# A change to a kernel

A Trainium2 kernel in raw Bass. Each change is traced through the code before it is run; then its result is given, and at the end why.

## The inputs

From the reference program:

~~~python
D_MODEL = 1024
BATCH = 1
SEQ = 512
DEPTH = 1
D_MIX = D_MODEL
D_A = D_MIX // 2
D_B = D_MIX - D_A
N_HEADS_A = 8
HEAD_DIM_A = D_A // N_HEADS_A
N_GROUPS_B = 8
GROUP_DIM_B = D_B // N_GROUPS_B
CHUNK = 128
CONV_WIDTH = 31
D_IN = 2 * D_A + 2 * D_B
D_FF = -(-8 * D_MODEL // (3 * 256)) * 256
N_MOD = 6
EPS = 1e-6
DEPTH_2 = 2
HEAD_DIM = 64
FOX_HEADS = 8
NSA_HEADS = 8
NSA_KV_GROUPS = 2
NSA_GROUP_SIZE = NSA_HEADS // NSA_KV_GROUPS
CMP_BLOCK = 32
CMP_STRIDE = 16
SLC_BLOCK = 64
N_SELECT = 16
WINDOW = 512
Q_BLOCK = 128
POOL_WINDOWS = (2, 4, 8, 16)
POOL_GROUP = D_MODEL // len(POOL_WINDOWS)
FFN_HIDDEN = -(-8 * D_MODEL // (3 * 256)) * 256
RMS_EPS = 1e-6
NEG_INF = -1e30
BIG = 1e30
N_EVEN = (DEPTH_2 + 1) // 2
N_ODD = DEPTH_2 // 2
MIX_WIDTH = (FOX_HEADS + NSA_HEADS) * HEAD_DIM
KV_DIM = NSA_KV_GROUPS * HEAD_DIM
IN_COLS = sum(IN_SIZES)
_drawn_inputs = setup_inputs
def setup_inputs(seed=0):
    out = dict(first_inputs(seed))
    for name, value in second_inputs(seed + 1).items():
        if name != "x":
            out[name + "_2"] = value
    return out
def setup_inputs(seed=0):
    import zlib
    import numpy as np
    out = dict(_drawn_inputs(seed))
    spreads = {}
    factors = {'b_in': 4.644, 'a_ln_g': 4.483, 'a_ln_b': 8.0, 'b_conv_b': 4.27, 'b_gn_b': 6.684}
    for name, (base, spread) in spreads.items():
        noise = np.random.default_rng([zlib.crc32(name.encode()), seed]).standard_normal(out[name].shape)
        drawn = base * np.exp(spread * noise) if base else spread * noise
        out[name] = __import__('jax').numpy.asarray(drawn.astype(out[name].dtype))
    for name, factor in factors.items():
        out[name] = (out[name] * factor).astype(out[name].dtype)
    return out
~~~

## The kernel

This version passes the check below. Parts that the changes do not touch are left out, as marked.

~~~python
from contextlib import ExitStack
import numpy as np
import concourse.bass as bass
from concourse import mybir
F32 = mybir.dt.float32
F32R = mybir.dt.float32r
ALU = mybir.AluOpType
ACT = mybir.ActivationFunctionType
P = 128
S = 512
D = 1024
C = D // P
TC = S // P
DA = D // 2
CA = DA // P
HA = 8
GB = 8
TAPS = 31
FF = 2816
CF = FF // P
KH = CF // 2
NH = 8
DH = 64
# ... lines 24 to 33 stand in the diff
for _n, _w in _SIZES:
    COL[_n] = _at
    _at += _w
NVEC = _at
ADA_N = 8
ADA_A = 2 * C
ADA_B = (ADA_N - 4) * C
# ... lines 41 to 45 left out
ROUND, N0, O0 = {}, {}, {}
# ... lines 47 to 49 left out
    ROUND[_n], N0[_n], O0[_n] = _r, _b, _o
# ... lines 51 to 53 left out
def build_program(nc, xT, vec, ada_w, w_in, w_out, ffi, ffo, ln_rows, ws, bs, att_w, att_out, bf, pe, w1, w2,
                  pool_w, f2i, f2o, outT):
    ctx = ExitStack()
    with ctx:
        def sb(name, shape, dt=F32):
            return ctx.enter_context(nc.sbuf_tensor(name, shape, dt))
# ... lines 60 to 65 left out
        HH = sb("h_hi", [P, C, S], F32R)
        with ExitStack() as sub:
            HS = sub.enter_context(nc.sbuf_tensor("h_scratch", [P, C, S], F32))
        HL = sb("h_lo", [P, C, S], F32R)
        TMP = sb("tmp", [P, 2, S])
        TMP2 = sb("tmp2", [P, 2, S])
        VEC = sb("vec_sb", [P, NVEC])
        MOD = sb("mod", [P, 64])
# ... lines 74 to 78 left out
        STAT = sb("stat", [P, 16])
        NHALF = sb("nhalf", [P, 4])
        ACC = TMP2[:, 0, :]
        DG = TMP2[:, 1, :]
        LX, LA, LE, NG = TMP[0:NH, 0, :], TMP[0:NH, 1, :], TMP2[0:NH, 0, :], TMP2[0:3 * NH, 1, :]
        PS = [ctx.enter_context(nc.psum_tensor(f"bank{i}", [P, S], F32)) for i in range(2)]
        QB = ctx.enter_context(nc.psum_tensor("bank23", [P, 2, S], F32))
        TB = ctx.enter_context(nc.psum_tensor("bank45", [P, 2, S], F32))
# ... lines 87 to 93 stand in the diff
            U = lb("u_act", [P, CA, S])
            V = lb("v_act", [P, CA, S])
            Y = lb("y_pad", [P, CA, S + TAPS])
            SIG = lb("sig", [P, S])
            CV = lb("conv", [P, CA, S])
            VT = lb("v_tok", [P, TC, DA])
            LNR = lb("ln_rows_sb", [P, 2, DA])
            WS = lb("ws_sb", [P, HA, P])
            BS = lb("bs_sb", [P, CA, P])
            YA = V
# ... lines 104 to 106 left out
            BN = lb("bn", [P, TC, 6])
            MV = lb("mv", [P, TC, 2])
            R32 = lb("r32", [P, 3, 32])
            AAC = lb("ada_acc", [P, 2, D])
            YP = lb("y_shifted", [P, 2, 4, S + 4 * (QUADS - 1)])
            WC = lb("conv_w_tiles", [P, 2, 4 * QUADS, 32])
            D32 = lb("eye32", [P, 32])
            AWB = lb("ada_w", [P, 4, D])
            R8 = SIG[0:GB, :]
        with ExitStack() as life:
# ... lines 117 to 120 left out
            AH = lb2("ao_hi", [P, C, S], F32R)
            AL = lb2("ao_lo", [P, C, S], F32R)
# ... lines 123 to 125 left out
            PT = lb2("p_t", [P, 2, 2 * S])
            FQ = [lb2(f"fq{i}", [P, S]) for i in range(2)]
            FK = [lb2(f"fk{i}", [P, S]) for i in range(2)]
            NQ = [lb2(f"nq{i}", [P, S]) for i in range(2)]
            KS = lb2("k_slc", [P, S])
            KW = lb2("k_win", [P, S])
            VF = lb2("vf", [P, S])
            VST = lb2("v_slc_tok", [P, TC, P])
            VWT = lb2("v_win_tok", [P, TC, P])
            FVT = lb2("fv_tok", [P, TC, P])
# ... lines 136 to 140 left out
            MSK = lb2("mask", [P, S])
# ... lines 142 to 151 left out
            ALB = lb2("alibi", [P, 2, S])
# ... lines 153 to 174 left out
        ev = [sem(f"bank{i}_evacuated") for i in range(2)]
        raw_used = sem("raw_block_used")
        ld_ada = [sem(f"ada_block_loaded{i}") for i in range(4)]
        ada_used = sem("ada_block_added")
# ... lines 179 to 181 left out
        ada_sum = sem("ada_vector_summed")
        ld_x, ld_vec, ld_ln, ld_ws, ld_bs, ld_att = (sem(n) for n in (
            "x_loaded", "vec_loaded", "ln_loaded", "ws_loaded", "bs_loaded", "att_const_loaded"))
        const_ready, pool_chain, c_ready, mod_ready = (sem(n) for n in (
# ... lines 186 to 194 left out
        n_sq = sem("norm_squares")
# ... lines 196 to 215 left out
        nj, at = {}, [0] * 6
        for q, (k, *counts) in enumerate(kinds):
            nj[k] = Norm(q + 1, at, counts[2])
            at = [a + b for a, b in zip(at, counts)]
        def split_hi(n, par, s, kc, rnd, first=False):
            nc.scalar.wait_ge(ld[s], 16 * (rnd + 1))
            if not first:
                nc.scalar.wait_ge(mm, n - 1)
            nc.scalar.activation(WH[par][:, 0:kc * P], RAW[s][:, 0:kc * P], ACT.Copy).then_inc(whi, 1)
        def split_lo(n, par, s, kc):
            nc.vector.wait_ge(whi, n + 1)
            nc.vector.tensor_tensor(WL[par][:, 0:kc * P], RAW[s][:, 0:kc * P],
                                    WH[par][:, 0:kc * P].bitcast(F32), ALU.subtract).then_inc(wlo, 1)
# ... lines 229 to 259 left out
        def block(n, par, kc, hi, lo, k0, bank, start, stop, ready=None, between=None):
            pe_ = nc.tensor
            pe_.wait_ge(wlo, n + 1)
            for k in range(kc):
                if ready is not None:
                    pe_.wait_ge(n_lo, ready + k + 1)
                w_h, w_l = WH[par][:, k * P:(k + 1) * P], WL[par][:, k * P:(k + 1) * P]
                pe_.matmul(bank[:, :], w_h, hi[:, k0 + k, :], start=start and k == 0, stop=False)
                pe_.matmul(bank[:, :], w_h, lo[:, k0 + k, :], start=False, stop=False)
                last = pe_.matmul(bank[:, :], w_l, hi[:, k0 + k, :], start=False, stop=stop and k == kc - 1)
                if between is not None and k < kc - 1:
                    between(k)
            last.then_inc(mm, 1)
# ... lines 273 to 318 left out
        def pe_sum(nj_):
            nc.tensor.wait_ge(n_acc, nj_.acc_end)
            for i in range(TC):
                m = nc.tensor.matmul(NS[:, i:i + 1], ACC[:, i * P:(i + 1) * P], ONE[:, 0:1], start=True, stop=True)
            m.then_inc(n_used, 1)
        def pe_bcast(nj_, bank=None):
            nc.tensor.wait_ge(n_dg, nj_.count)
            nc.tensor.matmul((RB if bank is None else bank)[:, :], ONE[:, :], DG, start=True, stop=True).then_inc(n_rb, 1)
# ... lines 327 to 337 left out
        def dve_mean(nj_, width):
            nc.vector.wait_ge(n_used, nj_.used + 1)
            nc.vector.tensor_scalar(STAT[:, 0:4], NS[:, 0:4], 1.0 / width, EPS, ALU.mult, ALU.add).then_inc(n_ms, 1)
        def dve_diag(nj_, width, mean=True):
            if mean:
                dve_mean(nj_, width)
            diag(nj_, 4)
# ... lines 345 to 368 left out
        def sq_p1(k):
            return (U if k < CA else V)[:, k % CA, :]
        def sq_m(k):
            return M[:, k, :]
        def act_squares(nj_, K, src, ready, dst):
            for k in range(K):
                ready(k)
                nc.scalar.activation(dst(k), src(k), ACT.Square).then_inc(n_sq, 1)
# ... lines 377 to 383 left out
        def act_parts(nj_, K, k0=0, shift=None):
            for k in range(K):
# ... lines 386 to 388 left out
                else:
                    nc.scalar.activation(HH[:, k0 + k, :], TMP[:, k % 2, :], ACT.Identity,
                                         bias=shift(k)).then_inc(n_hi, 1)
# ... lines 392 to 411 left out
        def vcol(name, k):
            return VEC[:, COL[name] + k:COL[name] + k + 1]
# ... lines 414 to 455 left out
        def dve_add_normed(nj_, xs):
            nc.vector.wait_ge(n_rb, nj_.count)
            def add(k):
# ... lines 459 to 516 left out
        def dve_ffi_scaled(name, s, g, t, rq):
# ... lines 518 to 522 left out
            else:
                nc.vector.wait_ge(s["silu"], j + 1)
                nc.vector.wait_ge(wlo, N0[name] + 4 * g + t + 2)
                nc.vector.tensor_tensor(TMP2[:, t // 2, :], TMP[:, t // 2, :], PS[1][:, :],
                                        ALU.mult).then_inc(ev[1], 1)
                nc.vector.wait_ge(ev[1], O0[name] // 2 + j + 1)
                nc.vector.tensor_tensor(TMP2[:, t // 2, :], TMP2[:, t // 2, :], RQ, ALU.mult).then_inc(s["hid"], 1)
                nc.vector.wait_ge(s["hid_hi"], j + 1)
                nc.vector.tensor_tensor(FL[:, bass.ds(j, 1), :], TMP2[:, t // 2:t // 2 + 1, :],
                                        FH[:, bass.ds(j, 1), :].bitcast(F32), ALU.subtract).then_inc(s["hid_lo"], 1)
        def dve_ffi(name, s, g, t):
            j, o = 2 * g + t // 2, O0[name] // 2 + 2 * g + t // 2
            if t % 2 == 1:
                nc.vector.wait_ge(mm, N0[name] + 4 * g + t + 1)
                nc.vector.wait_ge(ev[0], o + 1)
                nc.vector.wait_ge(wlo, N0[name] + 4 * g + t + 2)
                nc.vector.tensor_tensor(TMP2[:, t // 2, :], TMP[:, t // 2, :], PS[1][:, :],
                                        ALU.mult).then_inc(ev[1], 1)
                nc.vector.wait_ge(s["hid_hi"], j + 1)
# ... lines 542 to 548 stand in the diff
            "vcf", "vct", "vctc", "vt", "vtc")}
        a6 = {k: sem("a6_" + k) for k in (
            "sel", "stg", "fvt", "fvc", "qk", "sc", "cs", "ex", "cm", "rc", "nm", "tr", "pt", "pv", "oh", "ol")}
        p10 = {k: sem("p10_" + k) for k in ("u", "z", "cs", "d", "e", "h", "in", "inv")}
# ... lines 553 to 561 left out
        def _(sp):
            sp.dma_start(VEC[:, :], vec).then_inc(ld_vec, 16)
            def load(s, src, width):
                sp.dma_start(RAW[s][:, 0:width], src).then_inc(ld[s], 16)
# ... lines 566 to 569 left out
            sp.dma_start(X[:, :, :], xT).then_inc(ld_x, 16)
            with sp.Fori(1, 4) as r:
                for s in range(4):
                    sp.wait_ge(raw_used, 4 * (r - 1) + s + 1)
                    load(s, ada_block(4 * r + s), D)
            def load_ada(i, src):
                sp.dma_start(AWB[:, i % 4, :], src).then_inc(ld_ada[i % 4], 16)
            for s in range(4):
                sp.wait_ge(raw_used, ADA_A - 3 + s)
                load(s, w_in[s], D)
# ... lines 580 to 599 stand in the diff
                    for h in range(HA):
                        half = h % 2
                        sp.dma_start(BS[64 * half:64 * half + 64, h // 2, :], bs[h:h + 1, :].to_broadcast([64, P])).then_inc(ld_bs, 16)
# ... lines 603 to 613 stand in the diff
                        sp.wait_ge(wlo, N0[name] + 4 * g + s - 3)
                        load(s, src[bass.ds(base + 4 * g + s, 1), :, :].rearrange("a p n -> (a p) n"), width)
            stream("ffi0", ffi, C * P)
            stream("ffo0", ffo, KH * P)
# ... lines 618 to 622 left out
            for s in range(4):
                sp.wait_ge(wlo, N0["ffi2"] - 3 + s)
                load(s, pool_w[s], 4 * P)
            for s in range(4):
                sp.wait_ge(raw_used, ADA_A + s + 1)
# ... lines 628 to 630 left out
            for k in range(C):
                sp.wait_ge(xs[4], k + 1)
# ... lines 633 to 635 left out
        def _(pool):
# ... lines 637 to 656 left out
            chain(pool.memset(Y[:, :, S + TAPS - 1:S + TAPS], 0.0))
            chain(pool.tensor_tensor(D32[:, :], IDN[:, 0:32], IDN[:, 32:64], ALU.add))
            for t in (2, 3):
                chain(pool.tensor_tensor(D32[:, :], D32[:, :], IDN[:, 32 * t:32 * t + 32], ALU.add))
            pool.memset(ONE[:, :], 1.0).then_inc(const_ready, 1)
            for b in range(2):
                pool.sem_inc(ev[b], 1)
            pool_sum(nj["n1"], C, sq_p1)
# ... lines 665 to 678 stand in the diff
                               pattern=[[0, HA], [1, P]], channel_multiplier=-1).then_inc(const_ready, 1)
            pool.wait_ge(j1["msv"], 1)
            pool.tensor_tensor(STAT[:, 12:16], STAT[:, 8:12], NHALF[:, :], ALU.pow).then_inc(j1["rsv"], 1)
            for q, sq in (("nb", lambda k: Y[:, k, 0:S]), ("na", sq_p1)):
                pool_sum(nj[q], CA, sq)
                pool_rsqrt(nj[q])
            pool_rsqrt(nj["n2"])
            pool.wait_ge(ada_sum, 6)
# ... lines 687 to 736 left out
            for r, q in (("r1", "q1"), ("r2", "q2")):
# ... lines 738 to 746 left out
                if q == "q2":
                    for k in range(C):
# ... lines 749 to 752 left out
                        pool.tensor_tensor(PTM[:, k % 2, :], PCS[:, k % 2, 16:], PCS[:, k % 2, 16 - w:16 - w + S],
                                           ALU.subtract).then_inc(p10["e"], 1)
# ... lines 755 to 758 left out
        def _(pe_):
            def ada_sums(j, bank, sem_, count):
                pe_.wait_ge(sem_, count)
                for k in range(C):
                    acc = (AAC[:, j % 2, :] if j < ADA_N - 2 else LACC[:, j - ADA_N + 2, :])[:, k * P:(k + 1) * P]
                    m = pe_.matmul(bank[:, C * j + k:C * j + k + 1], acc, ONE[:, 0:1],
                                   start=True, stop=True)
                m.then_inc(ada_sum, 1)
            pe_.wait_ge(const_ready, 1)
            pe_sum(nj["n1"])
# ... lines 769 to 781 stand in the diff
                            pe_.wait_ge(wlo, n + 1)
                        pe_.wait_ge(n_lo, ready + step + 1)
                        m = part(0, order[step], step)
                        if step == C - 1:
                            m.then_inc(mm, 1)
                    if step >= LAG:
                        if step == LAG:
                            pe_.wait_ge(ev[1], bank_count)
                            pe_.wait_ge(wlo, n + 2)
# ... lines 791 to 818 stand in the diff
                pe_.wait_ge(j1["rc"], 1)
                for i in range(TC):
                    m = pe_.transpose(NS[0:GB, i * P:(i + 1) * P], R32[:, 2, 8 * i:8 * i + 8], IDN[:, :])
                m.then_inc(j1["r8t"], 1)
            def group_scale(c):
# ... lines 824 to 835 stand in the diff
                        m = pe_.transpose((PS[2], PS[3], PS[4], PS[7])[i][:, c * P:(c + 1) * P],
                                          V[:, c, i * P:(i + 1) * P], IDN[:, :])
                    m.then_inc(j1["vt"], 1)
            def spatial(c):
                if c == 0:
                    pe_.wait_ge(const_ready, 2)
                    pe_.wait_ge(j1["ln"], TC)
                if c >= 2:
                    pe_.wait_ge(j1["ya1"], c - 1)
                for i in range(TC):
                    for h in range(2):
                        m = pe_.matmul(PS[2 + c % 2][64 * h:64 * h + 64, i * P:(i + 1) * P],
# ... lines 848 to 886 stand in the diff
            pe_phase("ffi0", HH, HL, nj["n2"].lo)
            for j in range(2):
                ada_sums(ADA_N - 2 + j, PS[5], late_used, C * (j + 1))
            pe_down("ffo0", ff[0]["hid_lo"])
            pe_sum(nj["nf"])
            pe_bcast(nj["nf"])
            pe_sum(nj["q0"])
            pe_bcast(nj["q0"])
            def lin(name, g, t, ready=None, between=None):
                pe_.wait_ge(ev[t % 2], O0[name] // 2 + 2 * g + t // 2)
# ... lines 897 to 900 left out
            pe_.wait_ge(ev[1], O0["att5"] // 2 + 1)
# ... lines 902 to 923 left out
            def lin_step(name, j, k, first=None, last=None):
                t, n = j % 2, N0[name] + j
                hi, lo = (AH, AL) if name == "att_out" else (HH, HL)
# ... lines 927 to 960 left out
            def qk(it, x):
# ... lines 962 to 977 left out
                else:
                    L = (i + 1) * P
# ... lines 980 to 989 left out
            def turn(it, x):
                kind, i = PAIRS[x]
                X_ = NP_ * it + x
# ... lines 993 to 1008 left out
            def pv(it, x):
                kind, i = PAIRS[x]
                X_ = NP_ * it + x
# ... lines 1012 to 1024 left out
                else:
                    vt = {"fox": FVT, "slc": VST, "win": VWT}[kind]
# ... lines 1027 to 1091 left out
            pe_sum(nj["r4"])
            pe_bcast(nj["r4"])
        @blk.scalar
        def _(act):
            act.wait_ge(ld_vec, 16)
            act.activation(CACT[:, :], VEC[:, COL["c"]:COL["c"] + C], ACT.Silu).then_inc(c_ready, 1)
            act.wait_ge(ld_x, 16)
            act_squares(nj["n1"], C, lambda k: X[:, k, :], lambda k: None, sq_p1)
# ... lines 1100 to 1134 stand in the diff
                if n < 8:
                    if n % 2 == 0:
                        act.activation(V[:, c, :], PS[0][:, :], ACT.Identity, bias=vcol("b_in", n)).then_inc(ev[0], 1)
                    else:
                        if c >= 1:
                            act.wait_ge(j1["y"], c)
                        act.activation(SIG[:, :], PS[1][:, :], ACT.Sigmoid, bias=vcol("b_in", n)).then_inc(ev[1], 1)
                elif n < 12:
                    if n == 8:
                        act.wait_ge(j1["y"], CA)
# ... lines 1145 to 1154 stand in the diff
                         lambda g, t: act_gated(nj["n2"], "w_out", 4 * g + t, t % 2, 2 * g + t // 2))
            act_parts(nj["n2"], C, shift=lambda k: MOD[:, 24 + k:25 + k])
            phase_splits("ffi0", act, act_step, lambda g, t: act_ffi("ffi0", ff[0], g, t))
            phase_splits("ffo0", act, act_step,
                         lambda g, t: act_gated(nj["nf"], "ffo0", 2 * g + t // 2, t // 2, g) if t % 2 else None)
            act_squares(nj["q0"], C, lambda k: X[:, k, :], lambda k: act.wait_ge(xs[0], k + 1), sq_m)
            act_parts(nj["q0"], C)
            def evac5(g, t):
                act.wait_ge(mm, N0["att5"] + 4 * g + t + 1)
                bank, b = PS[t % 2], t % 2
                if (g, t) == (0, 0):
                    act.wait_ge(ld_small, 16 * 3)
                    act.activation(LX, bank[0:NH, :], ACT.Identity, bias=BF[:, 0:1]).then_inc(ev[b], 1)
# ... lines 1168 to 1170 left out
                    act.activation(LA, LE, ACT.Ln, bias=1.0).then_inc(a5["lnx"], 1)
# ... lines 1172 to 1204 left out
            def att_block(j):
# ... lines 1206 to 1208 left out
                dst = (FQ[j // 4 % 2], FK[j // 4 % 2], VF, NQ[j // 4 % 2])[t]
                act.activation(dst[:, :], PS[t % 2][:, :], ACT.Copy, scale=(1.0, 0.125)[t in (0, 3)]).then_inc(ev[t % 2], 1)
            def take(it, x):
                kind, i = PAIRS[x]
                X_ = NP_ * it + x
# ... lines 1214 to 1217 left out
                dst = PT[0:rows, X_ % 2, :].rearrange("p (h s) -> p h s", h=2)
                act.activation(dst[:, :, 0:L], TB[0:rows, :, 0:L], ACT.Copy).then_inc(a6["pt"], 1)
            def exp(it, x):
                kind, i = PAIRS[x]
                X_ = NP_ * it + x
# ... lines 1223 to 1227 left out
                else:
                    L = (i + 1) * P
# ... lines 1230 to 1293 left out
        def _(dve):
# ... lines 1295 to 1310 left out
            dve.tensor_tensor(MOD[:, 0:16], PS[5][:, 0:16], VEC[:, COL["ada_b"]:COL["ada_b"] + 16], ALU.add).then_inc(mod_ready, 2)
            dve.wait_ge(mod_ready, 2)
# ... lines 1313 to 1315 left out
            gain(0, 8, "norm1").then_inc(mod_ready, 1)
            dve.wait_ge(mod_ready, 3)
            dve_parts(nj["n1"], C, lambda k: X[:, k, :], lambda k: GS[:, 0, k:k + 1], shift=lambda k: MOD[:, k:k + 1],
                      between=lambda k: split_lo(1, 1, 1, C) if k == 1 else None)
            def ada_add(i):
                j, k = divmod(i, C)
                dve.wait_ge(ld_ada[i % 4], 16 * (i // 4 + 1))
                if i:
                    dve.wait_ge(ada_used, i)
                if k == 0:
                    dve.wait_ge(ada_sum, j + 1)
                    dve.tensor_scalar(AAC[:, j % 2, :], AWB[:, i % 4, :], CACT[:, 0:1], None, ALU.mult).then_inc(ada_used, 1)
                else:
# ... lines 1329 to 1390 stand in the diff
            dve_parts(nj["nb"], CA, lambda k: CV[:, k, :], lambda k: vcol("on_b", k), k0=CA, bank=PS[4], between=mean_a)
# ... lines 1392 to 1407 stand in the diff
            dve_diag(nj["n2"], D, mean=False)
            dve.wait_ge(mod_ready, 7)
            dve_parts(nj["n2"], C, lambda k: X[:, k, :], lambda k: GS[:, 1, k:k + 1],
                      shift=lambda k: MOD[:, 24 + k:25 + k])
            dve.wait_ge(ada_sum, 6)
            dve.tensor_tensor(MOD[:, 40:48], PS[5][:, 40:48], VEC[:, COL["ada_b"] + 40:COL["ada_b"] + 48], ALU.add).then_inc(mod_ready, 1)
            phase_splits("ffi0", dve, dve_step, lambda g, t: dve_ffi("ffi0", ff[0], g, t))
            dve.wait_ge(ff[0]["hid_lo"], CF)
            dve.wait_ge(ada_sum, ADA_N)
            dve.tensor_tensor(MOD[:, 48:64], PS[5][:, 48:64], VEC[:, COL["ada_b"] + 48:COL["ada_b"] + 64], ALU.add).then_inc(mod_ready, 1)
            dve.wait_ge(mod_ready, 9)
            gain(2, 56, "normf").then_inc(mod_ready, 1)
            dve.wait_ge(mod_ready, 10)
# ... lines 1421 to 1488 left out
            def score(it, x):
                kind, i = PAIRS[x]
                X_ = NP_ * it + x
# ... lines 1492 to 1508 left out
                else:
                    L = (i + 1) * P
                    for half in range(2):
                        bias = MSK[:, S - L:S] if kind == "fox" else ALB[:, half, S - L:S]
# ... lines 1513 to 1515 left out
            def norm(it, x):
                kind, i = PAIRS[x]
                X_ = NP_ * it + x
# ... lines 1519 to 1539 left out
                else:
                    L = (i + 1) * P
# ... lines 1542 to 1593 left out
                dve.scalar_tensor_tensor(PUT[:, k, :], X[:, k, :], vcol("norm_g2", 32 + k), RB2[:, :], ALU.mult,
                                         ALU.mult).then_inc(p10["u"], 1)
# ... lines 1596 to 1636 left out
def _cols(v):
    return v.reshape(-1, P).T
def _layout(a):
    w = a["w_in"][0]
    u, v, val, gate = (_blocks(w[:, i * DA:(i + 1) * DA]) for i in range(4))
    order = [x for c in range(CA) for x in (val[c:c + 1], gate[c:c + 1])] + [v, u]
    b = _cols(a["b_in"][0])
    bu, bv, bval, bgate = (b[:, 4 * i:4 * i + 4] for i in range(4))
# ... lines 1645 to 1650 stand in the diff
        _cols(a["out_norm_a_g"][0]), _cols(a["out_norm_b_g"][0]), _cols(a["norm_g_2"].reshape(-1)),
        _cols(a["pool_scale_2"][0])], axis=1)
    f = _blocks(a["w_ffn_in"][0])
    gu = lambda g_, u_: np.stack([g_, u_], axis=1).reshape(2 * CF, P, D)
# ... lines 1655 to 1691 left out
~~~

## The check

Each version is built for the chip and then run in the instruction-level simulator with its race detector on. The run must end, and the outputs must be finite and agree with the reference within bounds. A version can fail by a data race, a semaphore race, a deadlock, NaN or inf, wrong values, a read of memory that it has not written, or a refusal by the build. The simulator fills memory that was never written with NaN and refuses most reads of bytes that still belong to an earlier tile.

## Change 1, to the kernel above

~~~diff
--- before.py
+++ after.py
@@ -24,10 +24,13 @@
 NCMP = (S // 16) - 1
 CMPB = 32
 QUADS = 8
+TAP_STEPS = {n: 6 if n < 4 else 5 for n in range(2, 8)}
+ADA_STEPS = [2, 2, 1, 1, 1, 1, 1, 1, 2, 2, 2, 2, 2, 0, 0, 0] + [2, 2, 2, 2, 1, 1, 1, 1]
+CHUNKS = (1, 0, 2, 3)
 EPS = 1e-6
 NEG = -1e30
 _SIZES = [("c", 8), ("ada_b", 64), ("norm1", 8), ("norm2", 8), ("normf", 8), ("b_in", 16), ("gn_g", 4),
-          ("gn_b", 4), ("conv_b", 4), ("conv_w", 4 * 32), ("on_a", 4), ("on_b", 4), ("norm_g2", 64),
+          ("gn_b", 4), ("conv_b", 4), ("conv_w", 4 * 32), ("conv_1", TAPS), ("on_a", 4), ("on_b", 4), ("norm_g2", 64),
           ("pool_s", 8)]
 COL = {}
 _at = 0
@@ -87,7 +90,7 @@
         PS += [QB[:, 0, :], QB[:, 1, :], TB[:, 0, :], TB[:, 1, :]]
         PS += [ctx.enter_context(nc.psum_tensor(f"bank{i}", [P, S], F32)) for i in (6, 7)]
         NS, RB, RB2 = PS[6], PS[7], PS[5]
-        PAD = sb("pad_to_row", [P, 20])
+        PAD = sb("pad_to_row", [P, 21])
         with ExitStack() as life:
             def lb(name, shape, dt=F32):
                 return life.enter_context(nc.sbuf_tensor(name, shape, dt))
@@ -542,7 +545,7 @@
                 nc.vector.tensor_tensor(FL[:, bass.ds(j, 1), :], TMP2[:, t // 2:t // 2 + 1, :],
                                         FH[:, bass.ds(j, 1), :].bitcast(F32), ALU.subtract).then_inc(s["hid_lo"], 1)
         j1 = {k: sem("p1_" + k) for k in (
-            "y", "yp0", "yp1", "wc", "cv", "vt", "vtc", "bn", "bna", "msv", "rsv", "ln1", "ln", "conv", "gm", "xc", "sq", "var", "v32", "sd", "rc",
+            "y", "yp0", "yp1", "wc", "cv", "tap", "vt", "vtc", "bn", "bna", "msv", "rsv", "ln1", "ln", "conv", "gm", "xc", "sq", "var", "v32", "sd", "rc",
             "r8t", "r8", "gb", "gx", "yb", "sp", "ya1", "ya")}
         a5 = {k: sem("a5_" + k) for k in (
             "xf", "abs", "ex", "lnx", "lf", "cs", "cr", "ctc", "ngt", "ngc", "hc", "g0", "g1t", "g1", "kc2", "kcf",
@@ -580,20 +583,26 @@
                 load_ada(s, ada_w[ADA_A + s])
             def shifted(c):
                 sp.wait_ge(j1["y"], c + 1)
-                if c >= 2:
-                    sp.wait_ge(j1["conv"], c - 1)
+                if c == 3:
+                    sp.wait_ge(j1["conv"], 1)
                 for t in range(4):
                     for g in range(4):
-                        sp.dma_start(YP[32 * t:32 * t + 32, c % 2, g, :],
-                                     Y[32 * g:32 * g + 32, c, t:t + S + 4 * (QUADS - 1)]).then_inc(j1[f"yp{c % 2}"], 16)
+                        sp.dma_start(YP[32 * t:32 * t + 32, (c - 1) % 2, g, :],
+                                     Y[32 * g:32 * g + 32, c, t:t + S + 4 * (QUADS - 1)]).then_inc(j1[f"yp{(c - 1) % 2}"], 16)
+            loaded = [4]
+            def ada_loads(end):
+                while loaded[0] < end:
+                    i = loaded[0]
+                    sp.wait_ge(ada_used, i - 3)
+                    load_ada(i, ada_w[ADA_A + i])
+                    loaded[0] += 1
             for n in range(12):
                 sp.wait_ge(wlo, n + 1)
                 load(n % 4, w_in[n + 4], D)
-                if n in (2, 4, 6, 8):
+                if n in (4, 6, 8):
                     shifted(n // 2 - 1)
-                for i in (2 * n + 4, 2 * n + 5):
-                    sp.wait_ge(ada_used, i - 3)
-                    load_ada(i, ada_w[ADA_A + i])
+                if n:
+                    ada_loads(sum(ADA_STEPS[:n]) + 4)
                 if n == 3:
                     sp.dma_start(LNR[:, :, :], ln_rows.rearrange("(o a) n -> o a n", o=1).to_broadcast([P, 2, DA])).then_inc(ld_ln, 16)
                     sp.dma_start(WS[:, :, :], ws).then_inc(ld_ws, 16)
@@ -603,11 +612,11 @@
             for t in range(4):
                 sp.wait_ge(wlo, 13 + t)
                 load(t, w_out[t], C * P)
+                ada_loads(sum(ADA_STEPS[:12 + t]) + 4)
             for t in range(4):
                 sp.wait_ge(wlo, N0["w_out"] + t + 1)
                 load(t, w_out[4 + t], C * P)
-                sp.wait_ge(ada_used, 25 + t)
-                load_ada(28 + t, ada_w[ADA_A + 28 + t])
+                ada_loads(min(sum(ADA_STEPS[:17 + t]) + 4, ADA_B))
             def stream(name, src, width, base=0, first=0):
                 with sp.Fori(first, G[name]) as g:
                     for s in range(4):
@@ -665,14 +674,14 @@
             pool_rsqrt(nj["n1"])
             def conv_tiles(c):
                 w = VEC[:, COL["conv_w"] + 32 * c:COL["conv_w"] + 32 * c + 32]
-                pool.tensor_tensor(WC[:, c % 2, :, :],
+                pool.tensor_tensor(WC[:, (c - 1) % 2, :, :],
                                    w.rearrange("p (a b) -> p a b", b=1).to_broadcast([P, 32, 32]),
                                    D32[:, :].rearrange("p (a b) -> p a b", a=1).to_broadcast([P, 32, 32]),
                                    ALU.mult).then_inc(j1["wc"], 1)
             pool.wait_ge(ld_vec, 16)
-            for c in range(CA):
-                if c >= 2:
-                    pool.wait_ge(j1["conv"], c - 1)
+            for c in range(1, CA):
+                if c == 3:
+                    pool.wait_ge(j1["conv"], 1)
                 conv_tiles(c)
             pool.wait_ge(ld_ws, 16)
             pool.affine_select(out=WS[:, :, :], in_=WS[:, :, :], compare_op=ALU.is_ge, fill=0.0, base=0,
@@ -769,13 +778,15 @@
             ada_sums(0, PS[5], raw_used, C)
             pe_bcast(nj["n1"])
             ada_sums(1, PS[5], raw_used, 2 * C)
-            def first_two(n, bank_count, order, ready):
+            def first_two(n, bank_count, order, ready, at=None):
                 def part(t, k, e):
                     w_h, w_l = WH[t][:, k * P:(k + 1) * P], WL[t][:, k * P:(k + 1) * P]
                     pe_.matmul(PS[t][:, :], w_h, HH[:, k, :], start=e == 0, stop=False)
                     pe_.matmul(PS[t][:, :], w_h, HL[:, k, :], start=False, stop=False)
                     return pe_.matmul(PS[t][:, :], w_l, HH[:, k, :], start=False, stop=e == C - 1)
                 for step in range(C + LAG):
+                    if at is not None:
+                        at(step)
                     if step < C:
                         if step == 0:
                             pe_.wait_ge(ev[0], bank_count)
@@ -791,28 +802,33 @@
                         m = part(1, order[step - LAG], step - LAG)
                 m.then_inc(mm, 1)
             def group_bank(c):
-                return PS[4] if c % 2 == 0 else PS[7]
+                return PS[4] if c in (0, 3) else PS[7]
             def conv(c):
-                pe_.wait_ge(j1[f"yp{c % 2}"], 256 * (c // 2 + 1))
-                pe_.wait_ge(j1["wc"], c + 1)
-                if c >= 2:
-                    pe_.wait_ge(j1["cv"], c - 1)
+                pe_.wait_ge(j1[f"yp{(c - 1) % 2}"], 256 * ((c - 1) // 2 + 1))
+                pe_.wait_ge(j1["wc"], c)
+                if c == 3:
+                    pe_.wait_ge(j1["cv"], 1)
                 for m_ in range(QUADS):
                     for g in range(4):
-                        m = pe_.matmul(PS[2 + c % 2][32 * g:32 * g + 32, :], WC[:, c % 2, QUADS * g + m_, :],
-                                       YP[:, c % 2, g, 4 * m_:4 * m_ + S], start=m_ == 0, stop=m_ == QUADS - 1)
+                        m = pe_.matmul(PS[2 + (c - 1) % 2][32 * g:32 * g + 32, :], WC[:, (c - 1) % 2, QUADS * g + m_, :],
+                                       YP[:, (c - 1) % 2, g, 4 * m_:4 * m_ + S], start=m_ == 0, stop=m_ == QUADS - 1)
                 m.then_inc(j1["conv"], 1)
-            def group_mean(c):
-                pe_.wait_ge(j1["cv"], c + 1)
-                if c == 1:
+            def group_mean(e):
+                c = CHUNKS[e]
+                if c:
+                    pe_.wait_ge(j1["cv"], c)
+                else:
+                    pe_.wait_ge(j1["tap"], TAPS + 1)
+                if e == 0:
                     pe_.wait_ge(n_t, nj["n1"].t + C)
-                if c >= 2:
-                    pe_.wait_ge(j1["xc"], c - 1)
+                if e >= 2:
+                    pe_.wait_ge(j1["xc"], e - 1)
                 pe_.matmul(group_bank(c)[:, :], GD[:, :], CV[:, c, :], start=True, stop=True).then_inc(j1["gm"], 1)
-            def group_var(c):
-                pe_.wait_ge(j1["sq"], c + 1)
+            def group_var(e):
+                c = CHUNKS[e]
+                pe_.wait_ge(j1["sq"], e + 1)
                 for i in range(TC):
-                    m = pe_.matmul(NS[:, 8 * i + 2 * c:8 * i + 2 * c + 2], TMP[:, c % 2, i * P:(i + 1) * P],
+                    m = pe_.matmul(NS[:, 8 * i + 2 * c:8 * i + 2 * c + 2], TMP[:, e % 2, i * P:(i + 1) * P],
                                    GSEL[:, :], start=True, stop=True)
                 m.then_inc(j1["var"], 1)
             def group_turn():
@@ -824,12 +840,12 @@
                 pe_.wait_ge(j1["r8"], 1)
                 pe_.wait_ge(j1["vtc"], TC)
                 if c >= 2:
-                    pe_.wait_ge(j1["gx"], c - 1)
+                    pe_.wait_ge(j1["gx"], 2)
                 pe_.matmul(group_bank(c)[:, :], SELG[:, c, :], R8[:, :], start=True, stop=True).then_inc(j1["gb"], 1)
             def v_tokens():
                 pe_.wait_ge(ev[0], 7)
                 pe_.wait_ge(ev[1], 7)
-                pe_.wait_ge(j1["cv"], CA)
+                pe_.wait_ge(j1["cv"], CA - 1)
                 pe_.wait_ge(j1["xc"], CA)
                 for i in range(TC):
                     for c in range(CA):
@@ -848,39 +864,45 @@
                                        VT[:, i, (2 * c + h) * 64:(2 * c + h + 1) * 64], WS[:, 2 * c + h, :],
                                        start=True, stop=True)
                 m.then_inc(j1["sp"], 1)
+            def inside(n, k):
+                if n == 12 and k == 4:
+                    v_tokens()
+                if n == 12 and k == 6:
+                    group_turn()
+                if n == 14 and k in (2, 6):
+                    spatial(k // 4 * 2)
+                    spatial(k // 4 * 2 + 1)
+                if n == 15 and k == 5:
+                    pe_sum(nj["nb"])
             first_two(0, 1, range(C), nj["n1"].lo)
             for n in range(2, 16):
                 pe_.wait_ge(ev[n % 2], n // 2 + 1)
-                block(n, n % 2, C, HH, HL, 0, PS[n % 2], True, True)
-                if n in (3, 5, 7, 9):
+                block(n, n % 2, C, HH, HL, 0, PS[n % 2], True, True, None, lambda k: inside(n, k))
+                if n in (5, 7, 9):
                     conv((n - 3) // 2)
-                if n in (4, 6, 8, 10):
-                    group_mean((n - 4) // 2)
-                if n in (5, 7, 9, 11):
-                    group_var((n - 5) // 2)
-                if n in (5, 9, 13):
-                    j = n // 4 + 1
+                for e in {6: (0,), 8: (1, 2), 10: (3,)}.get(n, ()):
+                    group_mean(e)
+                for e in {7: (0,), 9: (1, 2), 11: (3,)}.get(n, ()):
+                    group_var(e)
+                if n in (7, 13):
+                    j = 2 + n // 13
                     ada_sums(j, PS[5], ada_used, C * (j - 1))
-                if n == 12:
-                    group_turn()
-                    v_tokens()
-                if n in (13, 14):
-                    group_scale(2 * (n - 13))
-                    group_scale(2 * (n - 13) + 1)
-                if n == 14:
-                    spatial(0)
-                    spatial(1)
-            spatial(2)
-            spatial(3)
-            pe_sum(nj["nb"])
+                if n in (12, 13):
+                    group_scale(2 * (n - 12))
+                    group_scale(2 * (n - 12) + 1)
             pe_.wait_ge(j1["gx"], CA)
             pe_bcast(nj["nb"], PS[4])
-            pe_sum(nj["na"])
-            pe_bcast(nj["na"])
-            first_two(N0["w_out"], O0["w_out"] // 2, (4, 5, 6, 7, 0, 1, 2, 3), nj["nb"].lo)
+            def other_half(step):
+                if step == 1:
+                    pe_sum(nj["na"])
+                if step == 4:
+                    pe_bcast(nj["na"])
+            first_two(N0["w_out"], O0["w_out"] // 2, (4, 5, 6, 7, 0, 1, 2, 3), nj["nb"].lo, other_half)
             for n in range(2, C):
                 pe_.wait_ge(ev[n % 2], O0["w_out"] // 2 + n // 2)
                 block(N0["w_out"] + n, n % 2, C, HH, HL, 0, PS[n % 2], True, True)
+                if n == 6:
+                    ada_sums(4, PS[5], ada_used, C * 3)
             pe_sum(nj["n2"])
             pe_bcast(nj["n2"])
             ada_sums(5, PS[5], ada_used, C * 4)
@@ -1100,35 +1122,39 @@
             split_hi(0, 0, 0, C, R_P1, first=True)
             split_hi(1, 1, 1, C, R_P1, first=True)
             act_parts(nj["n1"], C, shift=lambda k: MOD[:, k:k + 1])
-            def before_block(n):
-                if n in (4, 6, 8, 10):
-                    c = (n - 4) // 2
-                    act.wait_ge(j1["conv"], c + 1)
-                    act.activation(CV[:, c, :], PS[2 + c % 2][:, :], ACT.Identity, bias=vcol("conv_b", c)).then_inc(j1["cv"], 1)
-                if n in (5, 7, 9, 11):
-                    c = (n - 5) // 2
-                    act.wait_ge(j1["xc"], c + 1)
-                    if c >= 2:
-                        act.wait_ge(j1["var"], c - 1)
-                    act.activation(TMP[:, c % 2, :], CV[:, c, :], ACT.Square).then_inc(j1["sq"], 1)
-                if n == 12:
-                    act.wait_ge(j1["v32"], 1)
-                    act.activation(R32[:, 1, :], R32[:, 0, :], ACT.Sqrt).then_inc(j1["sd"], 1)
-                if n == 13:
-                    act.wait_ge(j1["r8t"], 1)
-                    act.activation(R8[:, :], NS[0:GB, :], ACT.Copy).then_inc(j1["r8"], 1)
-                    for i in range(TC):
-                        act.wait_ge(j1["vt"], i + 1)
-                        act.activation(VT[:, i, :], (PS[2], PS[3], PS[4], PS[7])[i][:, :], ACT.Copy).then_inc(j1["vtc"], 1)
             def group_silu(c):
                 act.wait_ge(j1["gx"], c + 1)
                 act.activation(CV[:, c, :], CV[:, c, :], ACT.Silu, bias=vcol("gn_b", c),
                                scale=vcol("gn_g", c)).then_inc(j1["yb"], 1)
+            def before_block(n):
+                if n in (6, 8, 10):
+                    c = (n - 4) // 2
+                    act.wait_ge(j1["conv"], c)
+                    act.activation(CV[:, c, :], PS[2 + (c - 1) % 2][:, :], ACT.Identity, bias=vcol("conv_b", c)).then_inc(j1["cv"], 1)
+                for e in {7: (0,), 9: (1, 2), 11: (3,)}.get(n, ()):
+                    act.wait_ge(j1["xc"], e + 1)
+                    if e >= 2:
+                        act.wait_ge(j1["var"], e - 1)
+                    act.activation(TMP[:, e % 2, :], CV[:, CHUNKS[e], :], ACT.Square).then_inc(j1["sq"], 1)
+                if n == 12:
+                    act.wait_ge(j1["v32"], 1)
+                    act.activation(R32[:, 1, :], R32[:, 0, :], ACT.Sqrt).then_inc(j1["sd"], 1)
+                    for i in range(TC):
+                        act.wait_ge(j1["vt"], i + 1)
+                        act.activation(VT[:, i, :], (PS[2], PS[3], PS[4], PS[7])[i][:, :], ACT.Copy).then_inc(j1["vtc"], 1)
+                    act.wait_ge(j1["r8t"], 1)
+                    act.activation(R8[:, :], NS[0:GB, :], ACT.Copy).then_inc(j1["r8"], 1)
+                if n == 14:
+                    for c in range(CA):
+                        group_silu(c)
+                    act_squares(nj["nb"], CA, lambda k: CV[:, k, :], lambda k: act.wait_ge(j1["yb"], k + 1), lambda k: Y[:, k, 0:S])
+                if n == 15:
+                    act_squares(nj["na"], 3, lambda k: YA[:, k, :], lambda k: act.wait_ge(j1["ya"], k + 1), sq_p1)
             for n in range(16):
                 before_block(n)
                 if n < 14:
                     split_hi(n + 2, n % 2, (n + 2) % 4, C, R_P1 + (n + 2) // 4)
-                else:
+                elif n == 14:
                     split_hi(n + 2, n % 2, n - 14, C, ROUND["w_out"])
                 act.wait_ge(mm, n + 1)
                 b, c = n % 2, n // 2
@@ -1145,10 +1171,9 @@
                     act.activation(V[:, n - 8, :], PS[b][:, :], ACT.Gelu, bias=vcol("b_in", n)).then_inc(ev[b], 1)
                 else:
                     act.activation(U[:, n - 12, :], PS[b][:, :], ACT.Gelu, bias=vcol("b_in", n)).then_inc(ev[b], 1)
-            for c in range(CA):
-                group_silu(c)
-            act_squares(nj["nb"], CA, lambda k: CV[:, k, :], lambda k: act.wait_ge(j1["yb"], k + 1), lambda k: Y[:, k, 0:S])
-            act_squares(nj["na"], CA, lambda k: YA[:, k, :], lambda k: act.wait_ge(j1["ya"], k + 1), sq_p1)
+            act.wait_ge(j1["ya"], CA)
+            act.activation(sq_p1(3), YA[:, 3, :], ACT.Square).then_inc(n_sq, 1)
+            split_hi(17, 1, 1, C, ROUND["w_out"])
             act_parts(nj["nb"], CA, k0=CA)
             act_parts(nj["na"], CA)
             phase_splits("w_out", act, act_step,
@@ -1329,62 +1354,102 @@
                     dve.scalar_tensor_tensor(AAC[:, j % 2, :], AWB[:, i % 4, :], CACT[:, k:k + 1], AAC[:, j % 2, :],
                                              ALU.mult, ALU.add).then_inc(ada_used, 1)
             def group_bank(c):
-                return PS[4] if c % 2 == 0 else PS[7]
+                return PS[4] if c in (0, 3) else PS[7]
+            def tap(k):
+                w = VEC[:, COL["conv_1"] + k:COL["conv_1"] + k + 1]
+                dst = CV[:, 0, :] if k % 2 == 0 else ACC
+                if k >= 2:
+                    dve.wait_ge(j1["tap"], k - (1 if k < TAPS else 0))
+                if k == 0:
+                    ins = dve.tensor_scalar(dst, Y[:, 0, 0:S], w, vcol("conv_b", 0), ALU.mult, ALU.add)
+                elif k == 1:
+                    ins = dve.tensor_scalar(dst, Y[:, 0, 1:1 + S], w, None, ALU.mult)
+                elif k < TAPS:
+                    ins = dve.scalar_tensor_tensor(dst, Y[:, 0, k:k + S], w, dst, ALU.mult, ALU.add)
+                else:
+                    ins = dve.tensor_tensor(CV[:, 0, :], CV[:, 0, :], ACC, ALU.add)
+                ins.then_inc(j1["tap"], 1)
+            def tokens_normed():
+                for i in range(TC):
+                    dve.wait_ge(j1["vtc"], i + 1)
+                    dve.bn_stats(BN[:, i, :], VT[:, i, :]).then_inc(j1["bn"], 1)
+                for i in range(TC):
+                    dve.wait_ge(j1["bn"], i + 1)
+                    dve.bn_aggr(MV[:, i, :], BN[:, i, :]).then_inc(j1["bna"], 1)
+                dve.wait_ge(j1["bna"], TC)
+                dve.tensor_scalar(STAT[:, 8:12], MV[:, :, 1], EPS, None, ALU.add).then_inc(j1["msv"], 1)
+                dve.wait_ge(ld_ln, 16)
+                for i in range(TC):
+                    dve.scalar_tensor_tensor(VT[:, i, :], VT[:, i, :], MV[:, i, 0:1], LNR[:, 0, :], ALU.subtract,
+                                             ALU.mult).then_inc(j1["ln1"], 1)
+            def tokens_scaled():
+                dve.wait_ge(j1["rsv"], 1)
+                for i in range(TC):
+                    dve.wait_ge(j1["ln1"], i + 1)
+                    dve.scalar_tensor_tensor(VT[:, i, :], VT[:, i, :], STAT[:, 12 + i:13 + i], LNR[:, 1, :], ALU.mult,
+                                             ALU.add).then_inc(j1["ln"], 1)
+            def mixed(c):
+                dve.wait_ge(j1["sp"], c + 1)
+                dve.tensor_tensor(YA[:, c, :].rearrange("p (i t) -> p i t", i=TC),
+                                  PS[2 + c % 2][:, :].rearrange("p (i t) -> p i t", i=TC),
+                                  BS[:, c:c + 1, :].to_broadcast([P, TC, P]), ALU.add).then_inc(j1["ya1"], 1)
+            def gated(c):
+                dve.wait_ge(j1["ya1"], c + 1)
+                dve.wait_ge(ev[c % 2], 8 + c // 2)
+                dve.tensor_tensor(YA[:, c, :], YA[:, c, :], U[:, c, :], ALU.mult).then_inc(j1["ya"], 1)
+            taps_done, ada_done = [0], [0]
+            def ada_step(n):
+                for _ in range(ADA_STEPS[n]):
+                    ada_add(ada_done[0])
+                    ada_done[0] += 1
             def group_mult(c):
                 dve.wait_ge(j1["gb"], c + 1)
                 dve.tensor_tensor(CV[:, c, :], CV[:, c, :], group_bank(c)[:, :], ALU.mult).then_inc(j1["gx"], 1)
             for n in range(16):
-                if n in (5, 7, 9, 11):
-                    c = (n - 5) // 2
-                    dve.wait_ge(j1["gm"], c + 1)
+                for e in {7: (0,), 9: (1, 2), 11: (3,)}.get(n, ()):
+                    c = CHUNKS[e]
+                    dve.wait_ge(j1["gm"], e + 1)
                     dve.tensor_tensor(CV[:, c, :], CV[:, c, :], group_bank(c)[:, :], ALU.subtract).then_inc(j1["xc"], 1)
                 if n == 12:
                     dve.wait_ge(j1["var"], CA)
                     dve.tensor_scalar(R32[:, 0, :], NS[:, 0:32], EPS, None, ALU.add).then_inc(j1["v32"], 1)
                     dve.wait_ge(j1["sd"], 1)
                     dve.reciprocal(R32[:, 2, :], R32[:, 1, :]).then_inc(j1["rc"], 1)
-                if n in (14, 15):
-                    group_mult(2 * (n - 14))
-                    group_mult(2 * (n - 14) + 1)
+                    tokens_normed()
+                if n == 13:
+                    tokens_scaled()
+                    group_mult(0)
+                    group_mult(1)
+                if n == 14:
+                    group_mult(2)
+                    group_mult(3)
+                    dve.wait_ge(ld_bs, 16 * HA)
+                    mixed(0)
+                    mixed(1)
+                    gated(0)
+                    gated(1)
+                    mixed(2)
+                    mixed(3)
+                if n == 15:
+                    gated(2)
                 if n < 14:
                     split_lo(n + 2, n % 2, (n + 2) % 4, C)
-                else:
-                    split_lo(n + 2, n % 2, n - 14, C)
+                elif n == 14:
+                    split_lo(16, 0, 0, C)
                 if n < 8 and n % 2:
                     c = n // 2
                     dve.wait_ge(ev[1], c + 2)
                     dve.tensor_tensor(Y[:, c, TAPS - 1:TAPS - 1 + S], V[:, c, :], SIG[:, :], ALU.mult).then_inc(j1["y"], 1)
-                if n < 12:
-                    ada_add(2 * n)
-                    ada_add(2 * n + 1)
-                if n == 13:
-                    for i in range(TC):
-                        dve.wait_ge(j1["vtc"], i + 1)
-                        dve.bn_stats(BN[:, i, :], VT[:, i, :]).then_inc(j1["bn"], 1)
-                    for i in range(TC):
-                        dve.wait_ge(j1["bn"], i + 1)
-                        dve.bn_aggr(MV[:, i, :], BN[:, i, :]).then_inc(j1["bna"], 1)
-                    dve.wait_ge(j1["bna"], TC)
-                    dve.tensor_scalar(STAT[:, 8:12], MV[:, :, 1], EPS, None, ALU.add).then_inc(j1["msv"], 1)
-                    dve.wait_ge(ld_ln, 16)
-                    for i in range(TC):
-                        dve.scalar_tensor_tensor(VT[:, i, :], VT[:, i, :], MV[:, i, 0:1], LNR[:, 0, :], ALU.subtract,
-                                                 ALU.mult).then_inc(j1["ln1"], 1)
-                    dve.wait_ge(j1["rsv"], 1)
-                    for i in range(TC):
-                        dve.wait_ge(j1["ln1"], i + 1)
-                        dve.scalar_tensor_tensor(VT[:, i, :], VT[:, i, :], STAT[:, 12 + i:13 + i], LNR[:, 1, :], ALU.mult,
-                                                 ALU.add).then_inc(j1["ln"], 1)
-            dve.wait_ge(ld_bs, 16 * HA)
-            for c in range(CA):
-                dve.wait_ge(j1["sp"], c + 1)
-                dve.tensor_tensor(YA[:, c, :].rearrange("p (i t) -> p i t", i=TC),
-                                  PS[2 + c % 2][:, :].rearrange("p (i t) -> p i t", i=TC),
-                                  BS[:, c:c + 1, :].to_broadcast([P, TC, P]), ALU.add).then_inc(j1["ya1"], 1)
-                dve.wait_ge(j1["ya1"], c + 1)
-                dve.wait_ge(ev[c % 2], 8 + c // 2)
-                dve.tensor_tensor(YA[:, c, :], YA[:, c, :], U[:, c, :], ALU.mult).then_inc(j1["ya"], 1)
-            dve_diag(nj["nb"], DA)
+                    if c == 0:
+                        dve.wait_ge(j1["y"], 1)
+                for _ in range(TAP_STEPS.get(n, 0)):
+                    tap(taps_done[0])
+                    taps_done[0] += 1
+                ada_step(n)
+            dve_mean(nj["nb"], DA)
+            gated(3)
+            split_lo(17, 1, 1, C)
+            dve_diag(nj["nb"], DA, mean=False)
             def mean_a(k):
                 if k == 1:
                     dve_mean(nj["na"], DA)
@@ -1392,16 +1457,17 @@
             dve_diag(nj["na"], DA, mean=False)
             dve_parts(nj["na"], CA, lambda k: YA[:, k, :], lambda k: vcol("on_a", k))
             dve_clear_acc(nj["n2"])
-            dve.wait_ge(ada_sum, 5)
-            dve.tensor_tensor(MOD[:, 16:40], PS[5][:, 16:40], VEC[:, COL["ada_b"] + 16:COL["ada_b"] + 40], ALU.add).then_inc(mod_ready, 1)
+            dve.wait_ge(ada_sum, 3)
+            dve.tensor_tensor(MOD[:, 16:24], PS[5][:, 16:24], VEC[:, COL["ada_b"] + 16:COL["ada_b"] + 24], ALU.add).then_inc(mod_ready, 1)
             dve.tensor_tensor(PG[:, :], VEC[:, COL["pool_s"]:COL["pool_s"] + C],
                               VEC[:, COL["norm_g2"] + 40:COL["norm_g2"] + 48], ALU.mult).then_inc(mod_ready, 1)
             dve.wait_ge(mod_ready, 5)
             for n in range(C):
                 split_lo(N0["w_out"] + n + 2, n % 2, (n + 2) % 4, C)
                 dve_gated(nj["n2"], "w_out", (n, N0["w_out"] + n + 1), n % 2, 16)
-                ada_add(24 + n)
-            dve.sem_inc(mod_ready, 1)
+                ada_step(16 + n)
+            dve.wait_ge(ada_sum, 5)
+            dve.tensor_tensor(MOD[:, 24:40], PS[5][:, 24:40], VEC[:, COL["ada_b"] + 24:COL["ada_b"] + 40], ALU.add).then_inc(mod_ready, 1)
             dve_mean(nj["n2"], D)
             dve.wait_ge(mod_ready, 6)
             gain(1, 32, "norm2").then_inc(mod_ready, 1)
@@ -1645,6 +1711,7 @@
     b_cols = [x for c in range(CA) for x in (bval[:, c:c + 1], bgate[:, c:c + 1])] + [bv, bu]
     taps = np.concatenate([a["b_conv_w"][0], np.zeros((4 * QUADS - TAPS, DA), a["b_conv_w"].dtype)])
     conv = taps.reshape(QUADS, 4, CA, 4, 32).transpose(1, 4, 2, 3, 0).reshape(P, CA * 4 * QUADS)
+    conv = np.concatenate([conv, a["b_conv_w"][0][:, :P].T], axis=1)
     vec = np.concatenate([
         _cols(a["c"][0]), _cols(a["ada_b"][0]), _cols(a["ada_f_b"]), _cols(a["norm1_g"][0]), _cols(a["norm2_g"][0]),
         _cols(a["norm_f_g"]), *b_cols, _cols(a["b_gn_g"][0]), _cols(a["b_gn_b"][0]), _cols(a["b_conv_b"][0]), conv,
~~~

### Trace

1. Hunks in order.
 - Constants: TAP_STEPS, ADA_STEPS, CHUNKS; a `conv_1` column group of 31 in VEC.
 - PAD 20 to 21. Semaphore `tap` added.
 - SP: `shifted` only for c=1..3 with index (c-1)%2; ada loads paced by ADA_STEPS.
 - Pool: `conv_tiles` for c=1..3.
 - PE: `first_two` gets a hook `at`; `conv`, `group_mean`, `group_var`, `group_bank` (PS[4], PS[7]) renumbered; work moved inside blocks 12, 14, 15; `ada_sums` moved.
 - ACT: evacuation, squares, silu and VT copies moved; `split_hi(17)` after the loop.
 - DVE: `tap` chain in CV[:,0] and ACC; token norm, mixing and gating moved; MOD read split in two.
 - Host: `conv_1` weights appended.

2. Space and layout. VEC grows by 31*4 = 124 bytes, PAD by 4, so 128 in all. The total is not printed and the growth is small. `_SIZES` puts `conv_1` after `conv_w`, and the host concatenates `conv` (128 columns) with `[:, :P].T` (31), before `out_norm_a_g`. The columns agree.

3. Is the tap arithmetic right? TAP_STEPS gives 6+6+5*4 = 32 = TAPS+1 calls. Tap k reads `Y[:, 0, k:k + S]`, at most to column 542 of 543. The tile form has tap 4m+t over Y shifted by t+4m, the same weights and offset. Tap 0 adds the bias; even taps go to CV, odd to ACC, tap 31 adds them. Waits: tap 2 needs 1 (tap 0 done), tap 30 needs 29, tap 31 needs 31. Each covers the dst of k-2. Both pointer scalars are fp32, all starts are partition 0. Y chunk 0 is written in trip n=1 and followed by `dve.wait_ge(j1["y"], 1)`. The left pad is memset by Pool in lines left out; DVE has by then passed waits on PE results, and PE began with `wait_ge(const_ready, 1)`.

4. Does ACC (TMP2[:,0]) belong to someone else then? The n1 sum in ACC is read by `pe_sum`, which PE issues before `pe_bcast(nj["n1"])`; DVE has used that broadcast before the loop. The Trainium skill says matmuls complete in program order. The next writer is Pool's `pool_sum(nb)`, behind `wait_ge(j1["msv"], 1)`; msv follows vtc, vt, and PE's earlier wait for tap 32. Could `pool_sum` need ACC zero? It runs for nb and then na with no clear printed between, so it must initialise ACC itself. Closed.

5. Convolution ring. c=1,2,3 use YP/WC/PS slots 0,1,0. yp0 needs 256 then 512 (16 DMAs of 16 each per round); round two is issued only after conv 1. WC for c=3 waits conv 1, and wc counts 1,2,3 match `wait_ge(j1["wc"], c)`. PS[2] for c=3 waits cv 1, which ACT gives at n=6. Closed.

6. Group banks in order c=1,0,2,3: PS7, PS4, PS7, PS4. e=0 waits n_t for RB; e=2 waits xc 1 (PS7 read), e=3 xc 2 (PS4 read). TMP slot e%2: e=2 waits var 1, e=3 var 2. Cycle in trip 7? PE after block 6 needs cv 1 (ACT before block 6, conv 1 after block 5); DVE trip 7 needs gm 1; ACT before block 7 needs xc 1; PE `group_var(0)` needs sq 1. Linear. After block 8, mean(1) needs tap 32 from DVE trip 7 and mean(2) needs cv 2 from ACT before block 8. After block 9 var(1), var(2) need sq 2, 3; ACT gets xc 2, 3 from DVE trip 9. Block 11 closes e=3 alike.

7. Block 12. At k=4 `v_tokens` waits ev 7/7 (blocks 10, 11 evacuated), cv 3 and xc 4: these free PS2, PS3, PS4, PS7. At k=6 `group_turn` waits rc, from DVE trip 12 via ACT's sqrt before block 12, which precedes ACT's wait on vt. No cycle. The accumulating bank is PS[0]; the others are separate banks, so no `first_mm` touches it. DVE's `tokens_normed` waits vtc, then goes on to `split_lo(14)`; block 13 needs only wlo 14 from trip 11.

8. Blocks 13 and 14. `group_scale(0)`, `(1)` follow block 12 with r8 and vtc 4. c=2 (PS7) and c=3 (PS4) wait gx 2, covering both earlier reads. Spatial at block 14, k=2 needs ln 4 (trip 13); at k=6 it needs ya1 1 and 2, from `mixed(0)`, `mixed(1)`, before DVE's `gated(1)` wait on ev1 8 (block 13). `mixed(2)` waits sp 3, which PE gives inside block 14. ACT before block 14 needs gx 4 from the start of trip 14. No loop.

9. Block 15. ACT before it squares na for k=0..2 into U[:,k], after ya k+1, so `gated` has read U. ya 3 needs ev0 9, from ACT trip 14. U[:,3] is filled by the block-15 evacuation, and the square of YA[:,3] goes into it after ya 4. `pe_sum(nb)` at k=5 needs Pool over squares of trip 14. NS was last read by ACT's R8 copy, and PE waited r8. `split_hi(17)` waits mm 16; DVE meets `gated(3)` first, then `split_lo(17)`. The order agrees across the engines.

10. Overlap of the output norms. `at(1)` runs `pe_sum(na)`, behind `pool_sum(na)`, behind `pool_rsqrt(nb)`, so NS and ACC of nb are used. `at(4)` needs the diagonal of na, produced after DVE's nb parts. Those contain `mean_a` at k=1, which waits for `pe_sum(na)`, itself behind PE step 0's wait for the first n_lo. Is lo(0) issued before `between(1)`? The body of `dve_parts` is left out. A deadlock would need the low part of chunk 0 held behind the hook of chunk 1; nothing printed shows that, so the verdict does not rest on it. PS4 holds nb and PS7 na, separate banks; steps 0..3 use chunks 4..7 only.

11. Ada sequence. ADA_STEPS sums to 20 for 16 trips and 12 for eight: 32 = ADA_B. ada_used is 8 after trip 5, 16 after trip 10, 24 after w_out trip 1, so sums 2, 3, 4 after block 7, block 13 and w_out n=6 have their counts. AAC reuse: i=16 waits ada_sum 3, i=24 waits 4, both earlier on PE. Loads: SP trip n loads up to sum[:n]+4 after DVE trip n-1; with at most two adds a trip, DVE trip n needs only SP trip n-1. In the tail the ends are 22, 24, 24, 24, then 26, 28, 30, 32. Trip w_out 2 uses 24, 25, loaded at end 26. Closed.

12. MOD and PS[5]. DVE reads columns 16:24 after the na broadcast, hence after `ada_sums(3)`; `ada_sums(4)` waits ada_used 24, later on DVE than mod_ready 5. Columns 24:40 are read after ada_sum 5; `ada_sums(5)` on PE follows `pe_bcast(n2)`, which needs the n2 diagonal, after DVE waited mod_ready 6. mod_ready counts 5, 6, 7 are kept: the old `sem_inc` is replaced by the read's increment.

13. Weighing. No fault is found in the printed lines. The riskiest new access is ACC as tap scratch, closed by the n1 broadcast before it and `wait_ge(j1["msv"], 1)` after it. The remaining doubt is the hidden order in `dve_parts` around `mean_a`. The forecast is a pass.

Verdict before the run: it passes the check (chance of passing: 83 in 100).

### Result

The version passed the check. It also gave the right result on a Trainium2 chip.

## Why change 1 passed

A near version failed with a data race:

~~~text
PsumBankConflict: PSUM bank conflict (core 0): DVE READ(bank45) and the earlier PE WRITE(bank45) both use PSUM bank 4, partitions 0-31, and nothing orders them: the earlier instruction is PE instruction #316 and engine DVE is only synchronized with PE instructions through #315.
Prior Instruction I-1457 :  PE Matmult wait:S[p1_tap]>=32 out=[dt.float32@bank45_set:[[1024, 128], [1, 512]]] in=[dt.float32@conv_set:[[2048, 128], [1, 512]], dt.float32@gd_set:[[128, 128], [1, 128]]] start_tensor_calc=True stop_tensor_calc=True tile_size=(128, 128) tile_position=(0, 0)  update:S[p1_gm]++1
[cut]
~~~

From that version to this one:

~~~diff
--- before.py
+++ after.py
@@ -881,12 +881,8 @@
                 if n in (5, 7, 9):
                     conv((n - 3) // 2)
-                if n in (6, 8, 10):
-                    group_mean((n - 6) // 2 if n == 6 else n // 2 - 2)
-                if n == 8:
-                    group_mean(1)
-                if n in (7, 9, 11):
-                    group_var((n - 7) // 2 if n == 7 else (n - 5) // 2)
-                if n == 9:
-                    group_var(1)
+                for e in {6: (0,), 8: (1, 2), 10: (3,)}.get(n, ()):
+                    group_mean(e)
+                for e in {7: (0,), 9: (1, 2), 11: (3,)}.get(n, ()):
+                    group_var(e)
                 if n in (7, 13):
                     j = 2 + n // 13
@@ -898,5 +894,5 @@
             pe_bcast(nj["nb"], PS[4])
             def other_half(step):
-                if step == 3:
+                if step == 1:
                     pe_sum(nj["na"])
                 if step == 4:
~~~

The easiest place to break is the group means, because `gm` is one counter for four matmuls that alternate between two banks. DVE's subtract for entry `e` does `dve.wait_ge(j1["gm"], e + 1)` and then reads `group_bank(CHUNKS[e])`. That names the right matmul only if PE issues the means in the order of `e`. Here `for e in {6: (0,), 8: (1, 2), 10: (3,)}` does so: `gm` is 1, 2, 3, 4 for e = 0, 1, 2, 3.

In the near version, `n // 2 - 2` is 2 at block 8, so `group_mean(2)` ran first (PS[7]) and `group_mean(1)` followed. DVE's wait for `gm` 2, meant for e = 1, was met by the wrong matmul. It then read PS[4] while the matmul of c = 0 was unordered. The message fits: the PE matmul waits `p1_tap` >= 32, which only the c = 0 mean does, writes bank45, and is #316, while DVE is synchronized through #315, likely `group_mean(2)`. The DVE read is likely that subtract.

The rule is the message's, that two engines on one PSUM bank and partitions must be ordered. The Trainium skill's PSUM page agrees: the hardware does not arbitrate and raises `PSUM_COLLISION`. This version also ran right on a chip; no chip run of the near version is shown.

The trace in hindsight. The forecast was right. Step 6 came nearest the deciding point: it has the banks PS7, PS4, PS7, PS4, the `xc` and `sq` counts and the order `mean(1)` before `mean(2)`. It never matched `gm` to `e + 1` for e = 1, 2, 3, so the risk that the near version shows was passed over, and step 13 named ACC instead. Step 10 rested on the left-out body of `dve_parts`; the run settles that `mean_a` causes no deadlock there. Step 4 inferred, without the left-out body of `pool_sum`, that it initialises ACC, and step 3 relied on an unprinted memset of the left pad; the passing result agrees with both.

To carry over. When a change reorders matmuls that share one counting semaphore, list the issue order with the count after each, and check that every consumer's wait value names the matmul whose bank it reads.
